# Transformer block with convolution and pooling branches and product-key expert layer

A Trainium2 kernel in raw Bass, and a series of changes to it. Each change is traced through the code, then its result is given.

The kernel drives five engine queues by hand with counting semaphores. The Tensor engine multiplies weight blocks split into a high and a low part, held in two alternating halves of `wHi`, `wLo` and PSUM. Scalar makes the activations and, with Pool's `high_of`, the high parts, Vector and Pool make the low parts, and `raw_used`, `prod_done`, `psum_free` and `gel_free` hand the buffers round. Vector's `search` and `select` pick the top 16 key pairs per head. Some tokens then gather expert rows through Pool, while the others go through 128 dense expert blocks with gates built from one-hot matmuls; `last_norm` sums squares for the closing normalisation.

## The inputs

The reference program's inputs, by name, type and shape:

~~~text
x_prompt: float32 [1, 128, 1024]
x_sample: float32 [1, 512, 1024]
state_rglru: float32 [1, 1, 2, 1024]
c: float32 [1, 1024]
c_ctx: float32 [1024]
norm1_g: float32 [1, 1024]
norm2_g: float32 [1, 1024]
w_mod: float32 [1, 1024, 6144]
b_mod: float32 [1, 6144]
w_in: float32 [1, 1024, 4608]
conv_w: float32 [1, 4, 1024]
conv_b: float32 [1, 1024]
rg_wa: float32 [1, 2, 16, 64, 64]
rg_ba: float32 [1, 2, 1024]
rg_wx: float32 [1, 2, 16, 64, 64]
rg_bx: float32 [1, 2, 1024]
rg_lambda: float32 [1, 2, 1024]
w_up_rnn: float32 [1, 1024, 1024]
pool_w: float32 [1, 4, 128, 128]
pool_b: float32 [1, 512]
pool_scale: float32 [1, 512]
w_up_pool: float32 [1, 512, 1024]
w_o: float32 [1, 1024, 1024]
peer_wq: float32 [1, 1024, 2048]
peer_keys: float32 [1, 8, 2, 128, 128]
peer_u: float32 [1, 16384, 1024]
peer_v: float32 [1, 16384, 1024]
final_g: float32 [1024]
~~~

## The kernel

This version passes the check below. Parts that the changes do not touch are left out, as marked.

~~~python
import concourse.bass as bass
from concourse import mybir
D = 1024
KC = D // 128
TA, TB = 128, 512
T = TA + TB
HALF = T // 2
NT = T // 128
HEADS, TOPK, NKEY = 8, 16, 128
SLOTS = HEADS * TOPK
EPS = 1e-6
RAW, SPL, SBANKS = 4, 2, 2
GAP = 3
W = TA + GAP + TB + 1
WH = W // 2
PADX = 16
PW = PADX + TA + PADX + TB + PADX
BIG = -3.0e38
UR, VR = 8, 4
KS = 64
TD = TB - KS
C0 = TA + KS
U1, U2 = 64, 64
GB = TD // 8
NG = SLOTS + KS * SLOTS // 128
D1 = 80
LAG = 2
CH, CK = 7, 5
PAIRS = 112
V_N1, V_N2, V_BMOD, V_CW, V_CB, V_BA, V_BX, V_LAM, V_PB, V_PS, V_FG, V_ST, V_END = (
    0, 8, 16, 64, 96, 104, 120, 136, 152, 156, 160, 168, 184)
NB = 112
NE = 128
B_U, B_V = NB, NB + NE
# ... lines 35 to 50 left out
def late_rows(b):
    n, over = NG - D1, U2 - LAG
    return range(D1 + b * n // over, D1 + (b + 1) * n // over) if 0 <= b < over else ()
def late_dots(b):
    block = {n: c for c in range(U2) for n in late_rows(c)}
    return [n for n in block if b == (block[n] + 1 if n >= NG - 16 else min(block[n] + LAG, block[NG - 16] + 1))]
# ... lines 57 to 72 left out
G = {p: n for n, p in enumerate(products())}
POS = {p: n for n, p in enumerate(stream())}
TURN = {m: n for n, m in enumerate(list(range(16)) + [m for name, m in stream() if name == "mod" and m >= 16])}
# ... lines 76 to 81 left out
P_U = len(G)
P_V = P_U + NE
N_PAIR = P_U // 2
MODC = 416
def MODB(m):
    return 0 if 30 <= m < 40 else 1
S_H1, S_PB, S_A, S_MG, S_H2, S_END = 0, 8, 12, 20, 28, 36
def hold(eng, sem, value, settled):
    eng.wait_ge(sem, value)
    eng.sem_inc(settled, 1)
class Chain:
    def __init__(self, eng, sem, settled):
        self.eng, self.sem, self.settled, self.total, self.base, self.n, self.looping = eng, sem, settled, 0, 0, 0, False
    def enter(self, i, per):
        if not self.looping:
            self.total, self.looping = self.total + self.n, True
        self.base, self.n, self.per = i * per + self.total, 0, per
    def leave(self, times):
        assert self.n == self.per, (self.n, self.per)
        self.total += times * self.per
        self.base, self.n, self.looping = self.total, 0, False
    def link(self, ins):
        ins.then_inc(self.sem, 1)
        self.n += 1
    def wait(self):
        if isinstance(self.base, int):
            self.eng.wait_ge(self.sem, self.base + self.n)
        else:
            hold(self.eng, self.sem, self.base + self.n, self.settled)
    def step(self, ins):
        self.link(ins)
        self.wait()
def build(nc, xT, posT, cT, vecs_d, iota_d, invc_d, gw_d, pw_d, keys_d, wblk, ublk, u_tab, v_tab, ident_d, iota128_d, gel_d, gate_d, yT, st_out):
    f32, f32r, u32, bf16 = mybir.dt.float32, mybir.dt.float32r, mybir.dt.uint32, mybir.dt.bfloat16
    ALU, ACT, AX = mybir.AluOpType, mybir.ActivationFunctionType, mybir.AxisListType
    ds = bass.ds
    keep = []
    def sb(name, shape, dt=f32):
        g = nc.sbuf_tensor(name, shape, dt)
        t = g.__enter__()
        keep.append(g)
        return t
    def free_to(mark):
        while len(keep) > mark:
            keep.pop().__exit__(None, None, None)
    def sem(name):
        return nc.semaphore(name).__enter__()
# ... lines 129 to 200 left out
    aLo = sb("aLo", [128, KC, T], f32r)
    sga = [sq[:, m % 2, :] if m < 2 or m >= 6 else sgaA[:, m - 2, :] for m in range(KC)]
    free_to(keys_mark)
    keysT = sb("keysT", [128, 16, NKEY])
    qf = [sq[:, 0, :], sq[:, 1, :]]
    S01 = sb("S01", [128, 4, NT * NKEY])
    v16 = sb("v16", [128, 2, 2, TOPK])
    i16 = sb("i16", [128, 3, 2, SLOTS], u32)
    cand = sb("cand", [128, PAIRS])
    cand2 = sb("cand2", [128, PAIRS])
    sw = sb("sw", [128, 2, NKEY])
    i1b = sb("i1b", [128, 2, SLOTS // 2], bf16)
    ab = sb("ab", [128, 2, SLOTS // 2], u32)
    abf = sb("abf", [128, 2, SLOTS // 2])
    CI = sb("CI", [128, 3, SLOTS], u32)
# ... lines 216 to 220 left out
    SC = sb("SC", [128, NT * SLOTS])
# ... lines 222 to 226 left out
    E = sb("E", [128, NG], u32)
    Eg = sb("Eg", [128, 2, 12], u32)
    actv = sb("actv", [128, NG])
    wgt = sb("wgt", [128, NG])
    rows = sb("rows", [128, VR, D])
    late_mark = len(keep)
    accB = sb("accB", [128, D])
    free_to(late_mark)
    ohB = sb("ohB", [128, 2, 4, 128])
    ohA = sb("ohA", [128, 2, 4, 128])
    acc, acc2 = htok, htok2
    P = [nc.psum_tensor(f"P{b}", [128, 2, 512], f32).__enter__() for b in range(4)]
    gate_flat = gate_d.rearrange("(c q) a b -> c (q a b)", c=8)
    gate_in = gate_flat.rearrange("c (p m) -> c p m", p=128)
    gate_out = gate_flat.rearrange("c (p n t) -> c p n t", p=128, n=NKEY)
    x_park = gate_flat[7].rearrange("(p m) -> p m", p=128)[:, 0:KC * T].rearrange("p (k t) -> p k t", k=KC)
    htokP = P[2][:, :, :].rearrange("p a n -> p (a n)")
    iotaP, i1P = P[3][:, 1, 0:16], P[3][:, 1, 16:16 + SLOTS].rearrange("p (a c) -> p a c", a=2)
    iota128P = P[3][:, 1, 16 + SLOTS:144 + SLOTS]
    def row(n):
        return rows[:, n, :] if n < VR else rowsX[:, n - VR, :]
    rrow = P[2][:, :, :].rearrange("p a n -> p (a n)")[:, 0:T]
    last_tiles = ((0, 0), (KS, 128 - KS), (C0, 0), (C0 + 128, 0), (384, KS), (512, 0))
    names = ("x_ld x_pk x_up c_ld pos_ld small_ld keys_ld x_sv x_re tb_ready x_ready ones_ready csig_ready c_ready sq_done sq_used ms_ready std_ready norm_t hA_ready "
             "hF_ready hi_ready lo_ready prod_done xpp_ready pooled_ready poolmm_done py_ready sp_e sp_ready "
             "conv_done gates_done sig_done gates_act dir_done a_ready merged_ready score_done S_ready "
             "head_done scm_ready exp_ready tr_done htok_ready e_ready row_free act_ready gel_ready acc_ready "
             "accT_done x3_ready y_ready y_st st_st st_ready dve_c act_c mod_ready pool_held dve_held "
             "w_hi act_held eg_ready gel_free bank_free gmm_done oh_ready sm_ready tr2_done wf_ready "
             "whi_ready wlo_ready same_ready sum_done hi_first psum_in c32_ready mrow_ready mod_tr rinv_ready rrow_done val_done ctx_ready accS_done pairs_ready ctx_sum first_mm mod_read").split()
    gel_st = [sem(f"gel_st{j}") for j in range(2)]
    gate_st = [sem(f"gate_st{j}") for j in range(2)]
    gs_ld = [sem(f"gs_ld{j}") for j in range(4)]
    gt_ld = [sem(f"gt_ld{j}") for j in range(2)]
    s = {n: sem(n) for n in names}
    raw_ld = [sem(f"raw_ld{j}") for j in range(RAW)]
# ... lines 263 to 267 left out
    def parts_of(m):
        return P[0 if m < 16 else 2 if m < 40 else 1][:, TURN[m] % 2, 0:128]
    def col(j):
        return vecs[:, j:j + 1]
    def vcol(j, n=1):
        return vecs[:, ds(j, n)]
    NSMALL = 5
    def used(eng, name, m):
        pos = POS[name, m]
        eng.wait_ge(raw_used[pos % RAW], pos // RAW)
    def evicted(eng, name, m):
        g = G[name, m]
        eng.wait_ge(psum_free[g % 2], g // 2 + 1)
    def multiplied(eng, name, m):
        eng.wait_ge(s["prod_done"], G[name, m] + 1)
# ... lines 283 to 328 left out
        def value_block(i, j):
            sp_.wait_ge(raw_used[j], i + B_V // RAW - 1)
            sp_.dma_start(raw[:, j, :], v_tab[ds(i * (RAW * 128) + j * 128, 128), :]).then_inc(raw_ld[j], 16)
        def gate_block(i, j):
            sp_.dma_start(gsr[:, j, :], gel_d[ds(i * 4 + j, 1), :, 0:TD].rearrange("a p n -> (a p) n")
                          ).then_inc(gs_ld[j], 16)
        def gate_rows(i, half, n):
            sp_.dma_start(gates4[half][:, :, :, :].rearrange("p c n t -> p c (n t)"),
                          gate_out[0:CK, :, ds(i * 8 + n, 4), :].rearrange("c p n t -> p c (n t)")).then_inc(gt_ld[half], 16)
# ... lines 338 to 377 left out
    def _(pool):
        def high_of(name, m):
            g, n = G[name, m], POS[name, m]
            pool.wait_ge(raw_ld[n % RAW], n // RAW * 16 + 16)
            pool.tensor_copy(wHi[:, g % 2, :], raw[:, n % RAW, :]).then_inc(s["hi_first"], 1)
# ... lines 383 to 392 left out
        def low(i, per, n):
            pool.wait_ge(s["w_hi"], i * per + (P_U + n + 1))
            pool.tensor_tensor(wLo[:, n % 2, :], raw[:, n % 4, :], wHi[:, n % 2, :].bitcast(f32),
                               ALU.subtract).then_inc(raw_used[n % 4], 1)
# ... lines 397 to 401 left out
        def indices(i, per, col, buf, at, n, count, last=True):
            pool.tensor_copy(Eg[:, buf, at:at + n], E[:, ds(col, n)]).then_inc(s["eg_ready"], 1)
            if last:
                hold(pool, s["eg_ready"], i * per + count, s["pool_held"])
        def gather(i, per, free, n, buf, at, tab):
            hold(pool, s["row_free"], i * per + free, s["pool_held"])
            pool.indirect_dma_start(out=row(n), out_offset=None, in_=tab,
                                    in_offset=bass.IndirectOffsetOnAxis(ap=Eg[:, buf, at:at + 1], axis=0)
                                    ).then_inc(row_ld[n], 16)
        for b in range(8):
            low(0, 0, b)
        pool.wait_ge(s["x_pk"], 16)
        pool.wait_ge(s["e_ready"], 1)
        pool.wait_ge(s["row_free"], UR)
        for b in range(8, U1):
            low(0, 0, b)
# ... lines 418 to 421 left out
        for b in range(U2):
            low(0, 0, U1 + b)
            for seq in late_rows(b):
                if seq == SLOTS:
                    pool.wait_ge(s["e_ready"], 2)
                if seq % 8 == 0:
                    indices(0, 0, seq, seq // 8 % 2, 0, 8, seq // 8 + 1)
# ... lines 429 to 435 left out
                indices(i, 4, i * 8 + (SLOTS + half * 4), half, 8, 4, NG // 8 + half * 2 + 2)
                for g in range(8):
                    v = half * 12 + g + g // 2
                    gather(i, 24, NG + UR - VR + v + 1, v % VR, half, g, v_tab)
                    if g % 2 == 1:
                        gather(i, 24, NG + UR - VR + v + 2, (v + 1) % VR, half, 8 + g // 2, v_tab)
        for k in (0, 2):
            pool.wait_ge(s["sq_done"], 2 * KC + k + 2)
            pool.tensor_tensor(hs[:, k, C0:T], hs[:, k, C0:T], hs[:, k + 1, C0:T], ALU.add).then_inc(s["pairs_ready"], 1)
    @block.tensor
    def _(pe):
        def cols(t2, k, h):
            return t2[:, k, h * HALF:(h + 1) * HALF]
        def product(name, m, hi, lo, kk=KC, settled=None):
            g = G[name, m]
# ... lines 451 to 464 left out
        def norm_sum(n):
            pe.wait_ge(s["sq_used"], (n + 1) * KC)
            for h in range(2):
                last = nc.tensor.matmul(P[2][:, h, 0:HALF], ones[:, :], rstd[:, h * HALF:(h + 1) * HALF],
                                        start=True, stop=True)
            last.then_inc(s["sum_done"], 1)
        def modulation_parts(m):
            b = TURN[m]
            pe.wait_ge(s["c32_ready"], 1)
            if m < RAW:
                src, done = raw[:, m, :], s["first_mm"]
# ... lines 476 to 492 left out
        def modulation_turn(m):
            pe.wait_ge(s["same_ready"], 1)
            pe.wait_ge(s["mrow_ready"], TURN[m] + 1)
            nc.tensor.matmul(P[3][:, MODB(m), MODC + m * 2:MODC + m * 2 + 2], mrow[:, TURN[m] % 2, :], same[:, 0:2],
                             start=True, stop=True).then_inc(s["mod_tr"], 1)
# ... lines 498 to 548 left out
        def turn_parts():
            while unturned:
                modulation_turn(unturned.pop(0))
        def modulations(name, m):
            turn_parts()
            for n in after(name, m):
                modulation_parts(n)
                unturned.append(n)
# ... lines 557 to 582 left out
        def scores(i, j):
            evicted(pe, "wq", i * 4 + j)
            if i * 4 + j < 2:
                pe.wait_ge(s["htok_ready"], j + 1)
            pr = 2 + j % 2
            if i * 4 + j >= 2:
                pe.wait_ge(s["S_ready"], i * 4 + j - 1)
            for t in range(NT):
                last = nc.tensor.matmul(P[pr][:, t // 4, (t % 4) * 128:(t % 4 + 1) * 128],
                                        qf[j % 2][:, t * 128:(t + 1) * 128],
                                        keysT[:, ds(i * 4 + j, 1), :].rearrange("p a n -> p (a n)"),
                                        start=True, stop=True)
            last.then_inc(s["score_done"], 1)
        def token_rows(n):
            if n:
                pe.wait_ge(s["mod_read"], 2)
            for k in range(KC):
                c0, c1 = ((0, TA), (TA, C0))[n]
# ... lines 601 to 608 left out
                    product("wq", i * 4 + j + 1, hHi, hLo)
                if i * 4 + j == 0:
                    token_rows(1)
                scores(i, j)
        pe.wait_ge(psum_free[0], N_PAIR)
        def expert_scores(i, n0, j):
            pe.wait_ge(raw_used[j], i + (B_U + n0) // 4)
            pe.wait_ge(s["gel_free"], i * 4 + (n0 + j + 1))
            for k in range(KC):
                for a, (w_, xs) in enumerate(((wHi, (hHi, hLo)), (wLo, (hHi,)))):
                    for b, x_ in enumerate(xs):
                        last = nc.tensor.matmul(P[0][:, j % 2, 0:TD], w_[:, j % 2, k * 128:(k + 1) * 128],
                                                x_[:, k, C0:T], start=(k == 0 and a == 0 and b == 0),
                                                stop=(k == KC - 1 and a == 1))
            last.then_inc(s["prod_done"], 1)
        with pe.Fori(0, U1 // 4 - 1) as i:
            for j in range(4):
                expert_scores(i, 0, j)
        for j in range(3):
            expert_scores(U1 // 4 - 1, 0, j)
        pe.wait_ge(s["sm_ready"], 1)
        for t in range(4):
            for dst, src in ((P[1][:, 0, :], keysel[:, 0, :]), (P[1][:, 1, :], keysel[:, 1, :]), (P[3][:, 0, :], SC)):
                last = nc.tensor.transpose(dst[:, t * 128:(t + 1) * 128], src[:, (t + 1) * 128:(t + 2) * 128],
                                           ident[:, :])
        last.then_inc(s["tr2_done"], 1)
        expert_scores(U1 // 4 - 1, 0, 3)
        def gates_of(i, j):
            for q in range(2):
                pe.wait_ge(s["oh_ready"], i * 8 + (j * 2 + q + 1))
                pe.wait_ge(s["bank_free"], i * 8 + (j * 2 + q + 1))
                for n in range(4):
                    last = nc.tensor.matmul(P[1][:, q, n * 128:(n + 1) * 128], ohB[:, q, n, :], ohA[:, q, n, :],
                                            start=True, stop=True)
                last.then_inc(s["gmm_done"], 1)
        with pe.Fori(0, GB // 4) as i:
            for j in range(4):
                expert_scores(i, U1, j)
                gates_of(i, j)
        with pe.Fori(GB // 4, U2 // 4) as i:
            for j in range(4):
                expert_scores(i, U1, j)
        def context_sums():
            pe.wait_ge(s["acc_ready"], 1)
            pe.wait_ge(s["x3_ready"], 2)
            for k in range(KC):
                last = nc.tensor.transpose(P[0][:, k // 4, (k % 4) * 128:(k % 4 + 1) * 128],
                                           acc[:, k * 128:(k + 1) * 128], ident[:, :])
            last.then_inc(s["accT_done"], 1)
            pe.wait_ge(s["same_ready"], 1)
            pe.wait_ge(s["x3_ready"], 3)
            for k in range(KC):
                last = nc.tensor.matmul(P[1][:, 0, k * KS:(k + 1) * KS], acc2[:, k * 128:(k + 1) * 128], sameK[:, :],
                                        start=True, stop=True)
            last.then_inc(s["accS_done"], 1)
        def last_norm():
            def sums(tile, src, first=False, final=False):
                c0 = last_tiles[tile][0]
                return nc.tensor.matmul(P[1][:, 1, 2 * tile:2 * tile + 2], src[:, c0:c0 + 128], ones[:, 0:2],
                                        start=first, stop=final)
            pe.wait_ge(s["x3_ready"], 4)
            for k in (0, 2, 4, 5, 6, 7):
                if k < 4:
                    pe.wait_ge(s["pairs_ready"], k // 2 + 1)
                else:
                    pe.wait_ge(s["sq_done"], 2 * KC + (k if k < 6 else k + 1) + 1)
                for tile in range(2, 6):
                    sums(tile, hs[:, k, :], first=(k == 0 and tile == 2))
            pe.wait_ge(s["ctx_sum"], 1)
            for tile in range(2):
                last = sums(tile, sq[:, 0, :], final=(tile == 1))
            last.then_inc(s["sum_done"], 1)
            pe.wait_ge(s["rinv_ready"], 1)
            for tile, (c0, skip) in enumerate(last_tiles):
                last = nc.tensor.matmul(rrow[:, c0 + skip:c0 + 128], rinv[:, tile, 0:1].broadcast_to([128, 128]),
                                        ident[:, skip:128], start=True, stop=True)
            last.then_inc(s["rrow_done"], 1)
        def values(i, j, first=False, final=False):
            pe.wait_ge(raw_used[j], i + B_V // 4)
            pe.wait_ge(s["wlo_ready"], i * 4 + (j + 1))
            for k in ((4, 5, 6, 7, 2, 3, 0, 1) if first else range(KC)):
                if first and k == 4:
                    pe.wait_ge(s["act_ready"], 1)
                if first and k == 2:
                    pe.wait_ge(s["bank_free"], 2 + 2 * GB)
                if first and k == 0:
                    pe.wait_ge(s["gel_free"], 2 + NE)
                for a, (w_, xs) in enumerate(((wHi, (wfHi, wfLo)), (wLo, (wfHi,)))):
                    for b, x_ in enumerate(xs):
# ... lines 698 to 700 left out
                if final:
                    last.then_inc(s["val_done"], 1)
                if final and k == 5:
                    context_sums()
# ... lines 705 to 715 left out
    def _(act):
        def actf(out, in_, f, **kw):
            return nc.scalar.activation(out, in_, f, **kw)
# ... lines 719 to 726 left out
        def mod_rows(name, m):
            for n in after(name, m):
                mod_row(n)
# ... lines 730 to 741 left out
        def split(g):
            name, m = products()[g]
            n, kk = POS[name, m], 512 if name == "upp" else D
            act.wait_ge(raw_ld[n % RAW], n // RAW * 16 + 16)
            if g >= 2:
                act.wait_ge(s["prod_done"], g - 1)
            actf(wHi[:, g % 2, 0:kk], raw[:, n % RAW, 0:kk], ACT.Copy).then_inc(s["w_hi"], 1)
        def w_hi(p, j, use, sl):
            act.wait_ge(raw_ld[j], use * 16 + 16)
            act.wait_ge(s["prod_done"], p - 1)
            actf(wHi[:, sl, :], raw[:, j, :], ACT.Copy).then_inc(s["w_hi"], 1)
        def his(n0, n, dst, src, ready, r0):
            with act.Fori(0, n) as k:
                act.wait_ge(ready, k + (r0 + 1))
                actf(dst[:, ds(k, 1), :], src[:, ds(k, 1), :], ACT.Copy).then_inc(s["hi_ready"], 1)
# ... lines 757 to 791 left out
        def halves(t2):
            return t2.rearrange("p (h n) -> p h n", h=2)
# ... lines 794 to 837 left out
        def upp_out(m):
            g = G["upp", m]
            split(g + 2)
            multiplied(act, "upp", m)
            actf(halves(tb[:, m, :]), P[g % 2][:, :, 0:HALF], ACT.Copy).then_inc(psum_free[g % 2], 1)
# ... lines 843 to 849 left out
        def out_of(name, m):
            {"xr": xr_out, "yr": yr_out, "gb": gb_out, "ga": ga_out, "upp": upp_out}[name](m)
# ... lines 852 to 894 left out
        def merged_hi(k):
            act.wait_ge(s["merged_ready"], k + 1)
            actf(hHi[:, k, :], hs[:, k, :], ACT.Copy).then_inc(s["hi_ready"], 1)
# ... lines 898 to 920 left out
        def s_out(j):
            act.wait_ge(s["score_done"], j + 1)
            pr = 2 + j % 2
            S_ = score_of(j)
            actf(S_[:, 0:512], P[pr][:, 0, :], ACT.Copy)
            actf(S_[:, 512:640], P[pr][:, 1, 0:128], ACT.Copy).then_inc(s["S_ready"], 1)
        def token_rows(n):
            act.wait_ge(s["tr_done"], n + 1)
# ... lines 929 to 938 left out
                q_out(j + 1)
            if j == 0:
                token_rows(1)
            s_out(j)
        act.wait_ge(s["S_ready"], 16)
        actf(htokP, htok[:, :], ACT.Copy)
        actf(iota128P, iota128[:, :], ACT.Copy)
        actf(iotaP, iota16[:, :], ACT.Copy).then_inc(s["psum_in"], 1)
        def gelu_out(i, n0, j):
            h = j % 2
            jj = (j + 2) % 4
            w_hi(i * 4 + (P_U + n0 + j + 2), jj, i + ((B_U + n0 + j + 2) // 4), h)
            act.wait_ge(s["prod_done"], i * 4 + (P_U + n0 + j + 1))
            if not (isinstance(i, int) and i * 4 + n0 + j < 2):
                act.wait_ge(gel_st[h], i * 32 + (n0 + j) // 2 * 16)
            actf(gel[:, h, :], P[0][:, h, 0:TD], ACT.Gelu_apprx_tanh).then_inc(s["gel_free"], 1)
            act.wait_ge(s["gel_free"], i * 4 + (n0 + j + 3))
            act.dma_start(gel_d[ds(i * 4 + (n0 + j), 1), :, 0:TD].rearrange("a p n -> (a p) n"), gel[:, h, :]
                          ).then_inc(gel_st[h], 16)
# ... lines 958 to 962 left out
        act.wait_ge(s["scm_ready"], 1)
        actf(SC[:, :], SCm, ACT.Exp).then_inc(s["exp_ready"], 1)
        for j in range(4):
            gelu_out(U1 // 4 - 1, 0, j)
        def value_halves(i, j):
            if not (isinstance(i, int) and j < 2):
                w_hi(i * 4 + (P_V + j), j, i + B_V // 4, j % 2)
            act.wait_ge(s["wf_ready"], i * 4 + (j + 1))
            act.wait_ge(s["prod_done"], i * 4 + (P_V + j - 1))
            actf(wfHi[j % 2][:, :], wf[j % 2][:, :], ACT.Copy).then_inc(s["whi_ready"], 1)
        def gate_block(ib, j, half, off):
            gelu_out(ib, U1, j)
            for q in range(2):
                act.wait_ge(s["gmm_done"], ib * 8 + (j * 2 + q + 1))
                dst = stage[:, half, :, ds(off + q * 4, 4)].rearrange("p n t -> p t n")
                actf(dst, P[1][:, q, :].rearrange("p (t n) -> p t n", t=4), ACT.Copy).then_inc(s["bank_free"], 1)
        def gates_of_chunk(c):
            half = (c + 1) % 2
            if c >= 2:
                act.wait_ge(gate_st[half], c // 2 * 16)
            if c < CK:
                with act.Fori(0, 2) as i:
                    for j in range(4):
                        gate_block(i + c * 2, j, half, i * 32 + j * 8)
                act.wait_ge(s["bank_free"], c * 16 + 18)
                act.dma_start(gate_in[c, :, :], stage[:, half, :, :].rearrange("p n t -> p (n t)")
                              ).then_inc(gate_st[half], 16)
            else:
                for b in range(8):
                    gate_block(c * 2 + b // 4, b % 4, half, b * 8)
        for c in range(CH):
            gates_of_chunk(c)
        for b in range(GB, U2):
            if b == U2 - 1:
                value_halves(0, 0)
            gelu_out(b // 4, U1, b % 4)
        act.wait_ge(s["act_ready"], 1)
        actf(wgt[:, :], actv[:, :], ACT.Gelu_apprx_tanh).then_inc(s["gel_ready"], 1)
        for j in range(1, 4):
            value_halves(0, j)
        with act.Fori(1, NE // 4) as i:
            for j in range(4):
                value_halves(i, j)
        for k in range(KC):
            if k == 6:
                act.wait_ge(s["ctx_ready"], 1)
                actf(hs[:, :, 0:C0], x2[:, :, 0:C0], ACT.Square).then_inc(s["sq_done"], 1)
            act.wait_ge(s["x3_ready"], k + 1)
            actf(hs[:, k, C0:T], x2[:, k, C0:T], ACT.Square).then_inc(s["sq_done"], 1)
        act.wait_ge(s["ms_ready"], 3)
        actf(rinv[:, :, :], rinv[:, :, :], ACT.Sqrt).then_inc(s["std_ready"], 1)
    @block.vector
    def _(dve):
        V = nc.vector
        ch = Chain(dve, s["dve_c"], s["dve_held"])
        def los(n0, n, dst, hi, src):
            with dve.Fori(0, n) as k:
                dve.wait_ge(s["hi_ready"], k + (n0 + 1))
                V.tensor_tensor(dst[:, ds(k, 1), :], src[:, ds(k, 1), :], hi[:, ds(k, 1), :].bitcast(f32),
                                ALU.subtract).then_inc(s["lo_ready"], 1)
        def mods(m0, cnt):
            dve.wait_ge(s["mod_tr"], m0 + cnt)
            for g in range(2):
                ch.link(V.tensor_tensor(mod[:, m0:m0 + cnt, g], P[3][:, MODB(m0), MODC + 2 * m0 + g:MODC + 2 * (m0 + cnt):2],
                                        vecs[:, V_BMOD + m0:V_BMOD + m0 + cnt], ALU.add))
            ch.wait()
        def scale(dst, m_sc, vg, ready):
            for g in range(2):
                last = V.scalar_tensor_tensor(out=dst[:, :, g], in0=mod[:, m_sc:m_sc + KC, g], scalar=1.0,
                                              in1=vecs[:, vg:vg + KC], op0=ALU.add, op1=ALU.mult)
            last.then_inc(ready, 1)
# ... lines 1034 to 1041 left out
        def mean_square(n):
            dve.wait_ge(s["sum_done"], n + 1)
            V.tensor_scalar(rstd[:, :].rearrange("p (h n) -> p h n", h=2), P[2][:, :, 0:HALF], 1.0 / D, EPS,
                            ALU.mult, ALU.add).then_inc(s["ms_ready"], 1)
        def inv_std(n):
            dve.wait_ge(s["std_ready"], n + 1)
            ch.step(V.reciprocal(rstd[:, :], rstd[:, :]))
# ... lines 1049 to 1104 left out
        def pooled_low(m):
            dve.wait_ge(s["hi_ready"], S_PB + m + 1)
            V.tensor_tensor(pbLo[:, m, :], pyf[:, :], pbHi[:, m, :].bitcast(f32), ALU.subtract
                            ).then_inc(s["lo_ready"], 1)
# ... lines 1109 to 1148 left out
        def flat(t3):
            return t3[:, :, :].rearrange("p h n -> p (h n)")
# ... lines 1151 to 1176 left out
        def pooled_gate(m):
            evicted(dve, "gb", m)
            evicted(dve, "upp", m)
            V.tensor_tensor(tb[:, m, :], tb[:, m, :], sgb[:, m % 2, :], ALU.mult).then_inc(s["tb_ready"], 1)
# ... lines 1181 to 1199 left out
        def merged_low(k):
            dve.wait_ge(s["hi_ready"], S_MG + k + 1)
            V.tensor_tensor(hLo[:, k, :], hs[:, k, :], hHi[:, k, :].bitcast(f32), ALU.subtract
                            ).then_inc(s["lo_ready"], 1)
        for m in range(KC):
# ... lines 1205 to 1209 left out
            evicted(dve, "upr", m)
            V.tensor_tensor(hs[:, m, :], hs[:, m, :], tb[:, m, :], ALU.add).then_inc(s["merged_ready"], 1)
            if m >= 3:
                merged_low(m - 3)
# ... lines 1214 to 1237 left out
        keysel4 = keysel[:, :, :].rearrange("p a (t c) -> p a t c", t=NT)
        def scores_of(h, t, p):
            return score_of(2 * h + p)[:, t * NKEY:(t + 1) * NKEY]
        def place(h, t, k0):
            c = t * SLOTS + h * TOPK + k0
            return SC[:, c:c + 8]
        def search(n, now, before):
            if now is not None:
                h, t = now
                v, ix = v16[:, n % 2, :, :], i16[:, t % 3, :, h * TOPK:(h + 1) * TOPK]
                for p in range(2):
                    last = V.max(v[:, p, 0:8], scores_of(h, t, p))
            if before is not None:
                hb, tb_ = before
                cx = CI[:, tb_ % 3, hb * TOPK:(hb + 1) * TOPK]
                last = V.max(place(hb, tb_, 0), cand[:, :])
            ch.step(last)
            if now is not None:
                for p in range(2):
                    V.max_index(ix[:, p, 0:8], v[:, p, 0:8], scores_of(h, t, p))
                for p in range(2):
                    last = V.match_replace(sw[:, p, :], v[:, p, 0:8], scores_of(h, t, p), BIG)
            if before is not None:
                V.max_index(cx[:, 0:8], place(hb, tb_, 0), cand[:, :])
                last = V.match_replace(cand2[:, :], place(hb, tb_, 0), cand[:, :], BIG)
            ch.step(last)
            if now is not None:
                for p in range(2):
                    last = V.max(v[:, p, 8:16], sw[:, p, :])
            if before is not None:
                last = V.max(place(hb, tb_, 8), cand2[:, :])
            ch.step(last)
            if now is not None:
                for p in range(2):
                    last = V.max_index(ix[:, p, 8:16], v[:, p, 8:16], sw[:, p, :])
            if before is not None:
                last = V.max_index(cx[:, 8:16], place(hb, tb_, 8), cand2[:, :])
            if now is not None:
                for (a0, a1, bs, c0) in ((0, 4, TOPK, 0), (4, TOPK, 4, 64)):
                    na = a1 - a0
                    last = V.tensor_tensor(cand[:, c0:c0 + na * bs].rearrange("p (a b) -> p a b", a=na),
                                           v[:, 0, a0:a1].unsqueeze(2).broadcast_to([128, na, bs]),
                                           v[:, 1, 0:bs].unsqueeze(1).broadcast_to([128, na, bs]), ALU.add)
            ch.step(last)
        def dots(i, per, n, vec):
            if isinstance(i, int) and i * per + n >= NG - 16:
                n = i * per + n
                i, b, uses = 0, n % VR, (NG - 16) // UR + (n - NG + 16) // VR
            else:
                b, uses = n % UR, n // UR
            dve.wait_ge(row_ld[b], i * (per // UR * 16) + (uses * 16 + 16))
            V.scalar_tensor_tensor(out=row(b), in0=row(b), scalar=1.0, in1=vec,
                                   op0=ALU.mult, op1=ALU.mult, accum_out=actv[:, ds(i * per + n, 1)]
                                   ).then_inc(s["row_free"], 1)
        dotted = [0, 0]
        def early_dots(n):
            for _ in range(min(n, dotted[1] - dotted[0])):
                dots(0, 0, dotted[0], htokP)
                dotted[0] += 1
        def select(t, h0, h1):
            n = (h1 - h0) * TOPK
            c, abn, abfn, ohn = CI[:, t % 3, h0 * TOPK:h1 * TOPK], ab[:, :, 0:n], abf[:, :, 0:n], oh[:, :, 0:n * TOPK]
            i1, io = (i1b, iota16[:, :]) if t == 0 else (i1P, iotaP)
            ch.link(V.tensor_copy(i1[:, :, 0:n], i16[:, t % 3, :, h0 * TOPK:h1 * TOPK]))
            ch.link(V.tensor_copy(abfn[:, 0, :], c))
            ch.step(V.tensor_scalar(abn[:, 0, :], c, 3, None, ALU.bitwise_and))
            ch.step(V.tensor_copy(abfn[:, 1, :], abn[:, 0, :]))
            ch.step(V.tensor_tensor(abfn[:, 1, :], abfn[:, 0, :], abfn[:, 1, :], ALU.subtract))
            ch.step(V.tensor_scalar(abfn[:, 1, :], abfn[:, 1, :], 3.0, -192.0, ALU.mult, ALU.add))
            ch.step(V.scalar_tensor_tensor(out=abfn[:, 1, :], in0=abfn[:, 0, :], scalar=64.0, in1=abfn[:, 1, :],
                                           op0=ALU.is_ge, op1=ALU.mult))
            ch.step(V.tensor_tensor(abn[:, 1, :], abfn[:, 0, :], abfn[:, 1, :], ALU.add))
            early_dots(1)
            V.tensor_scalar(abn[:, 0, :], abn[:, 1, :], 4, None, ALU.logical_shift_right)
            ch.step(V.tensor_scalar(abn[:, 1, :], abn[:, 1, :], 15, None, ALU.bitwise_and))
            ch.step(V.tensor_copy(abfn, abn))
            early_dots(1)
            o3 = ohn.rearrange("p a (k b) -> p a k b", b=TOPK)
            ch.step(V.tensor_tensor(o3, abfn.unsqueeze(3).broadcast_to([128, 2, n, TOPK]),
                                    io.unsqueeze(1).unsqueeze(1).broadcast_to([128, 2, n, TOPK]), ALU.is_equal))
            early_dots(1)
            for p in range(2):
                o4 = ohn[:, p, :].rearrange("p (h k b) -> p h k b", k=TOPK, b=TOPK)
                i4 = i1[:, p, 0:n].rearrange("p (h b) -> p h b", b=TOPK).unsqueeze(2).broadcast_to(
                    [128, h1 - h0, TOPK, TOPK])
                ins = V.tensor_tensor(o4, o4, i4, ALU.mult)
            ch.step(ins)
            early_dots(1)
            for p in range(2):
                ins = V.tensor_reduce(keysel4[:, p, t, h0 * TOPK:h1 * TOPK], ohn[:, p, :].rearrange("p (c b) -> p c b", b=TOPK),
                                      AX.X, ALU.add)
            ins.then_inc(s["head_done"], 1)
            early_dots(1)
# ... lines 1331 to 1344 left out
        for n, unit in enumerate(units + [None]):
# ... lines 1346 to 1350 left out
            if before is not None:
# ... lines 1352 to 1357 left out
                if hb == HEADS - 1 and tb_ < 2:
                    row_numbers(tb_, selects)
                    if tb_ == 0:
                        dve.wait_ge(s["psum_in"], 1)
                        dve.sem_inc(s["row_free"], UR)
                    else:
# ... lines 1364 to 1374 left out
        V.tensor_tensor(sc3, sc3, den[:, :].unsqueeze(2).broadcast_to([128, NT * HEADS, TOPK]), ALU.mult
                        ).then_inc(s["sm_ready"], 1)
        dotted[1] = D1 - 6
        early_dots(6)
        dve.wait_ge(s["sm_ready"], 1)
        for g in range(128 // KS):
            last = V.tensor_copy(SC2[g * KS:(g + 1) * KS, :], SC[0:KS, SLOTS + g * KS:SLOTS + (g + 1) * KS])
        ch.step(last)
        dve.wait_ge(s["tr2_done"], 1)
        V.tensor_copy(keysel[:, :, TA:T], P[1][:, :, :])
        ch.step(V.tensor_copy(SC[:, TA:T], P[3][:, 0, :]))
        def low(i, per, prod, n):
            dve.wait_ge(s["w_hi"], i * per + (prod + n + 1))
            V.tensor_tensor(wLo[:, n % 2, :], raw[:, n % 4, :], wHi[:, n % 2, :].bitcast(f32), ALU.subtract
                            ).then_inc(raw_used[n % 4], 1)
        def one_hots(b):
            for q in range(2):
                if b:
                    dve.wait_ge(s["gmm_done"], b * 2 + q - 1)
                c = C0 + b * 8 + q * 4
                V.tensor_tensor(ohB[:, q, :, :], iota128P.unsqueeze(1).broadcast_to([128, 4, 128]),
                                keysel[:, 1, c:c + 4].unsqueeze(2).broadcast_to([128, 4, 128]), ALU.is_equal)
                for n in range(4):
                    last = V.tensor_scalar(ohA[:, q, n, :], iota128[:, :], keysel[:, 0, c + n:c + n + 1],
                                           SC[:, c + n:c + n + 1], ALU.is_equal, ALU.mult)
                last.then_inc(s["oh_ready"], 1)
        def late_dot(n):
            if n == SLOTS:
                dve.wait_ge(s["row_free"], UR + SLOTS)
                ch.step(V.tensor_copy(htokP, htok2[:, :]))
            dots(0, 0, n, htokP)
        dotted[1] = D1
        early_dots(6)
        for b in range(U2):
            if b < GB:
                one_hots(b)
            for n in late_dots(b):
                late_dot(n)
        dve.wait_ge(s["row_free"], NG + UR)
        dve.sem_inc(s["act_ready"], 1)
        dve.wait_ge(s["bank_free"], 2 + 2 * GB)
        def start_sums():
            V.memset(accB[:, :], 0.0)
            V.memset(acc2[:, :], 0.0)
            ch.link(V.memset(acc[:, :], 0.0))
        def row_weights():
            dve.wait_ge(s["gel_ready"], 1)
            V.tensor_tensor(wgt[:, SLOTS:NG], wgt[:, SLOTS:NG], SC2[:, :], ALU.mult)
            ch.step(V.tensor_tensor(wgt[:, 0:SLOTS], wgt[:, 0:SLOTS], SC[:, 0:SLOTS], ALU.mult))
# ... lines 1424 to 1428 left out
        def weighs(i, c):
            weigh(i, c + c // 2, acc if c % 2 == 0 else accB, wgt[:, ds(i * 16 + c, 1)])
            if c % 2 == 1:
                weigh(i, c + c // 2 + 1, acc2, wgt[:, ds(i * 8 + (SLOTS + c // 2), 1)])
        def expert_weights(i, final=False):
            for j in range(16):
                half = j // 4 % 2
                if j % 4 == 0:
                    dve.wait_ge(gt_ld[half], i * 32 + (j // 8 * 16 + 16))
                dve.wait_ge(gs_ld[j % 4], i * 64 + (j // 4 * 16 + 16))
                if isinstance(i, int) and i == 0 and j == 1:
# ... lines 1440 to 1443 left out
                V.tensor_tensor(wf[j % 2][:, cut:TD].rearrange("p (c t) -> p c t", c=2),
                                stage[:, :, ds(i * 16 + j, 1), :].rearrange("p c a t -> p c (a t)"),
                                gsr[:, j % 4, cut:TD].rearrange("p (c t) -> p c t", c=2), ALU.mult
                                ).then_inc(s["wf_ready"], 1)
                if final:
                    for c in range(j - 3 + min(j // 4, 3), j - 2 + min((j + 1) // 4, 3)):
# ... lines 1450 to 1452 left out
                low(i, 16, P_V, j)
                dve.wait_ge(s["whi_ready"], i * 16 + (j + 1))
                V.tensor_tensor(wfLo[j % 2][:, :], wf[j % 2][:, :], wfHi[j % 2][:, :].bitcast(f32), ALU.subtract
                                ).then_inc(s["wlo_ready"], 1)
                if isinstance(i, int) and i == 0 and j == 0:
                    start_sums()
# ... lines 1459 to 1467 left out
        def latent_out(k):
            dve.wait_ge(s["val_done"], k + 1)
            V.scalar_tensor_tensor(out=x2[:, k, C0:T], in0=P[k // 2][:, k % 2, 0:TD], scalar=mod[:, 40 + k, 1:2],
                                   in1=x2[:, k, C0:T], op0=ALU.mult, op1=ALU.add).then_inc(s["x3_ready"], 1)
        for k in range(6):
            latent_out(k)
        dve.wait_ge(s["accT_done"], 1)
        for k in range(KC):
            V.scalar_tensor_tensor(out=x2[:, k, 0:TA], in0=P[0][:, k // 4, (k % 4) * 128:(k % 4 + 1) * 128],
                                   scalar=mod[:, 40 + k, 0:1], in1=x2[:, k, 0:TA], op0=ALU.mult, op1=ALU.add)
        dve.wait_ge(s["accS_done"], 1)
        for k in range(KC):
            last = V.scalar_tensor_tensor(out=x2[:, k, TA:C0], in0=P[1][:, 0, k * KS:(k + 1) * KS],
                                          scalar=mod[:, 40 + k, 1:2], in1=x2[:, k, TA:C0], op0=ALU.mult, op1=ALU.add)
        last.then_inc(s["ctx_ready"], 1)
        for k in range(6, KC):
            latent_out(k)
        dve.wait_ge(s["sq_done"], 2 * KC + 7)
        V.tensor_reduce(sq[:, 0, 0:C0], hs[:, :, 0:C0].rearrange("p k c -> p c k"), AX.X, ALU.add).then_inc(s["ctx_sum"], 1)
        dve.wait_ge(s["sum_done"], 3)
        V.tensor_scalar(rinv[:, :, :].rearrange("p t a -> p (t a)"), P[1][:, 1, 0:12], 1.0 / D, EPS,
                        ALU.mult, ALU.add).then_inc(s["ms_ready"], 1)
        dve.wait_ge(s["std_ready"], 3)
        V.reciprocal(rinv[:, :, :], rinv[:, :, :]).then_inc(s["rinv_ready"], 1)
        dve.wait_ge(s["rrow_done"], 1)
        for k in range(KC):
            V.scalar_tensor_tensor(out=hs[:, k, :], in0=x2[:, k, :], scalar=vecs[:, V_FG + k:V_FG + k + 1], in1=rrow,
                                   op0=ALU.mult, op1=ALU.mult).then_inc(s["y_ready"], 1)
    block.__exit__(None, None, None)
def layout(inputs):
# ... lines 1498 to 1500 left out
    def feat(v, n):
        return v.reshape(n, 128).T
    def blocks(w, order=None):
        K, M = w.shape
        b = w.reshape(K // 128, 128, M // 128, 128).transpose(2, 1, 0, 3).reshape(M // 128, 128, K)
        return b
# ... lines 1507 to 1511 left out
    cc = np.tile(np.arange(gridw, dtype=np.float32), TB // gridw)
# ... lines 1513 to 1549 left out
def kernel(**inputs):
# ... lines 1551 to 1556 left out
    args = [nc.dram_tensor("in_" + n, a.shape, f32, kind="ExternalInput").ap() for n, a in arrays.items()]
    args.append(nc.dram_tensor("gel_scratch", (NE, 128, TB), f32, kind="Internal").ap())
    args.append(nc.dram_tensor("gate_scratch", (NE, 128, TB), f32, kind="Internal").ap())
    args.append(nc.dram_tensor("yT", (128, KC, T), f32, kind="ExternalOutput").ap())
    args.append(nc.dram_tensor("st", (128, 2, KC), f32, kind="ExternalOutput").ap())
# ... lines 1562 to 1567 left out
~~~

## The check

Each version is built for the chip and then run in the instruction-level simulator with its race detector on. The run must end, and the outputs must be finite and agree with the reference within bounds. A version can fail by a data race (a PSUM bank conflict among them), a semaphore race, a deadlock, NaN or inf, wrong values, a read of memory that it has not written, or a refusal by the build. The simulator fills memory that was never written with NaN and refuses most reads of bytes that still belong to an earlier tile.

## Change 1, to the kernel above

This one passes the check and is taken as given; a later change starts from it.

~~~diff
--- before.py
+++ after.py
@@ -612,12 +612,13 @@
                 scores(i, j)
         pe.wait_ge(psum_free[0], N_PAIR)
         def expert_scores(i, n0, j):
-            pe.wait_ge(raw_used[j], i + (B_U + n0) // 4)
+            h = (n0 + j) % 2
+            pe.wait_ge(raw_used[(n0 + j) % 4], i + (B_U + n0 + j) // 4)
             pe.wait_ge(s["gel_free"], i * 4 + (n0 + j + 1))
             for k in range(KC):
                 for a, (w_, xs) in enumerate(((wHi, (hHi, hLo)), (wLo, (hHi,)))):
                     for b, x_ in enumerate(xs):
-                        last = nc.tensor.matmul(P[0][:, j % 2, 0:TD], w_[:, j % 2, k * 128:(k + 1) * 128],
+                        last = nc.tensor.matmul(P[0][:, h, 0:TD], w_[:, h, k * 128:(k + 1) * 128],
                                                 x_[:, k, C0:T], start=(k == 0 and a == 0 and b == 0),
                                                 stop=(k == KC - 1 and a == 1))
             last.then_inc(s["prod_done"], 1)
~~~

## Change 2, to the kernel above

~~~diff
--- before.py
+++ after.py
@@ -942,8 +942,7 @@
             s_out(j)
         act.wait_ge(s["S_ready"], 16)
         actf(htokP, htok[:, :], ACT.Copy)
-        actf(iota128P, iota128[:, :], ACT.Copy)
-        actf(iotaP, iota16[:, :], ACT.Copy).then_inc(s["psum_in"], 1)
+        actf(iota128P, iota128[:, :], ACT.Copy).then_inc(s["psum_in"], 1)
         def gelu_out(i, n0, j):
             h = j % 2
             jj = (j + 2) % 4
@@ -1241,6 +1240,7 @@
         def place(h, t, k0):
             c = t * SLOTS + h * TOPK + k0
             return SC[:, c:c + 8]
+        dotted = [0, 0]
         def search(n, now, before):
             if now is not None:
                 h, t = now
~~~

The change drops the Scalar copy of `iota16` into `iotaP`, moves the `psum_in` increment to the `iota128P` copy, and adds a binding of `dotted` before `search`. Two things are to be checked: whether `iotaP` holds the values of `iota16` when `select` reads it for `t` above 0, and whether `early_dots` and the later `dotted[1]` assignments share one counter.

`iotaP` is `P[3][:, 1, 0:16]`, and the removed `actf(iotaP, iota16[:, :], ACT.Copy)` was what put `iota16` there. The same columns are a target of `scores`: for odd `j`, `t` of 4 writes `P[3][:, 1, 0:128]`. Score 15 has `j` 3, so after `S_ready` of 16 these columns hold its products for token tile 4. `psum_in` now follows the `iota128P` copy, which fills columns 144 to 271 only.

For `t` above 0 `select` takes `io` from `iotaP` and tests `abfn`, integers 0 to 15, for `is_equal` against those real-valued scores. The one-hots come out empty, their product with `i1` is zero, and `tensor_reduce` leaves 0 in `keysel4` where key numbers belong. Tile 0 takes `iota16[:, :]` and stays right.

`dotted` is bound twice in one function body. The later `dotted = [0, 0]` replaces the first before `early_dots` is called, so `early_dots` and each `dotted[1]` assignment share one list. The 512 tokens of tiles 1 to 4 use the wrong experts.

Verdict: it gives wrong values.

Result: the version gave wrong values.

~~~text
output 0 (1, 128, 1024): relative error 2.346e-06 (under 2e-2 is asked for); farthest at (0, 24, 303): -140.51019287109375 for -140.51124572753906
output 1 (1, 512, 1024): relative error 8.025e-01 (under 2e-2 is asked for); farthest at (0, 6, 546): 119.79093170166016 for -124.19021606445312
output 2 (1, 1, 2, 1024): relative error 1.693e-06 (under 2e-2 is asked for); farthest at (0, 0, 1, 511): -8.919751167297363 for -8.919710159301758
~~~

## Change 3, on top of change 1

~~~diff
--- before.py
+++ after.py
@@ -22,6 +22,7 @@
 C0 = TA + KS
 U1, U2 = 64, 64
 GB = TD // 8
+G0 = U1 + 1
 NG = SLOTS + KS * SLOTS // 128
 D1 = 80
 LAG = 2
@@ -232,8 +233,8 @@
     late_mark = len(keep)
     accB = sb("accB", [128, D])
     free_to(late_mark)
-    ohB = sb("ohB", [128, 2, 4, 128])
-    ohA = sb("ohA", [128, 2, 4, 128])
+    pairs = sb("pairs", [128, 2, 2, 4, 128])
+    ohA, ohB = pairs[:, :, 0, :, :], pairs[:, :, 1, :, :]
     acc, acc2 = htok, htok2
     P = [nc.psum_tensor(f"P{b}", [128, 2, 512], f32).__enter__() for b in range(4)]
     gate_flat = gate_d.rearrange("(c q) a b -> c (q a b)", c=8)
@@ -252,7 +253,7 @@
              "conv_done gates_done sig_done gates_act dir_done a_ready merged_ready score_done S_ready "
              "head_done scm_ready exp_ready tr_done htok_ready e_ready row_free act_ready gel_ready acc_ready "
              "accT_done x3_ready y_ready y_st st_st st_ready dve_c act_c mod_ready pool_held dve_held "
-             "w_hi act_held eg_ready gel_free bank_free gmm_done oh_ready sm_ready tr2_done wf_ready "
+             "w_hi act_held eg_ready gel_free bank_free gmm_done oh_made oh_ready sm_ready tr2_done wf_ready "
              "whi_ready wlo_ready same_ready sum_done hi_first psum_in c32_ready mrow_ready mod_tr rinv_ready rrow_done val_done ctx_ready accS_done pairs_ready ctx_sum first_mm mod_read").split()
     gel_st = [sem(f"gel_st{j}") for j in range(2)]
     gate_st = [sem(f"gate_st{j}") for j in range(2)]
@@ -439,9 +440,11 @@
                     gather(i, 24, NG + UR - VR + v + 1, v % VR, half, g, v_tab)
                     if g % 2 == 1:
                         gather(i, 24, NG + UR - VR + v + 2, (v + 1) % VR, half, 8 + g // 2, v_tab)
-        for k in (0, 2):
-            pool.wait_ge(s["sq_done"], 2 * KC + k + 2)
-            pool.tensor_tensor(hs[:, k, C0:T], hs[:, k, C0:T], hs[:, k + 1, C0:T], ALU.add).then_inc(s["pairs_ready"], 1)
+        for k in range(1, 5):
+            pool.wait_ge(s["sq_done"], 2 * KC + k + 1)
+            if k > 1:
+                pool.wait_ge(s["pairs_ready"], k - 1)
+            pool.tensor_tensor(hs[:, 0, C0:T], hs[:, 0, C0:T], hs[:, k, C0:T], ALU.add).then_inc(s["pairs_ready"], 1)
     @block.tensor
     def _(pe):
         def cols(t2, k, h):
@@ -642,13 +645,14 @@
                     last = nc.tensor.matmul(P[1][:, q, n * 128:(n + 1) * 128], ohB[:, q, n, :], ohA[:, q, n, :],
                                             start=True, stop=True)
                 last.then_inc(s["gmm_done"], 1)
+        for n in range(U1, G0):
+            expert_scores(0, n, 0)
         with pe.Fori(0, GB // 4) as i:
             for j in range(4):
-                expert_scores(i, U1, j)
+                expert_scores(i, G0, j)
                 gates_of(i, j)
-        with pe.Fori(GB // 4, U2 // 4) as i:
-            for j in range(4):
-                expert_scores(i, U1, j)
+        for n in range(G0 + GB, NE):
+            expert_scores(0, n, 0)
         def context_sums():
             pe.wait_ge(s["acc_ready"], 1)
             pe.wait_ge(s["x3_ready"], 2)
@@ -668,13 +672,13 @@
                 return nc.tensor.matmul(P[1][:, 1, 2 * tile:2 * tile + 2], src[:, c0:c0 + 128], ones[:, 0:2],
                                         start=first, stop=final)
             pe.wait_ge(s["x3_ready"], 4)
-            for k in (0, 2, 4, 5, 6, 7):
-                if k < 4:
-                    pe.wait_ge(s["pairs_ready"], k // 2 + 1)
+            for k in (5, 0, 6, 7):
+                if k == 0:
+                    pe.wait_ge(s["pairs_ready"], 4)
                 else:
                     pe.wait_ge(s["sq_done"], 2 * KC + (k if k < 6 else k + 1) + 1)
                 for tile in range(2, 6):
-                    sums(tile, hs[:, k, :], first=(k == 0 and tile == 2))
+                    sums(tile, hs[:, k, :], first=(k == 5 and tile == 2))
             pe.wait_ge(s["ctx_sum"], 1)
             for tile in range(2):
                 last = sums(tile, sq[:, 0, :], final=(tile == 1))
@@ -946,8 +950,8 @@
         actf(iota128P, iota128[:, :], ACT.Copy)
         actf(iotaP, iota16[:, :], ACT.Copy).then_inc(s["psum_in"], 1)
         def gelu_out(i, n0, j):
-            h = j % 2
-            jj = (j + 2) % 4
+            h = (n0 + j) % 2
+            jj = (n0 + j + 2) % 4
             w_hi(i * 4 + (P_U + n0 + j + 2), jj, i + ((B_U + n0 + j + 2) // 4), h)
             act.wait_ge(s["prod_done"], i * 4 + (P_U + n0 + j + 1))
             if not (isinstance(i, int) and i * 4 + n0 + j < 2):
@@ -1407,8 +1411,8 @@
         dotted[1] = D1
         early_dots(6)
         for b in range(U2):
-            if b < GB:
-                one_hots(b)
+            if 0 <= U1 + b - G0 < GB:
+                one_hots(U1 + b - G0)
             for n in late_dots(b):
                 late_dot(n)
         dve.wait_ge(s["row_free"], NG + UR)
@@ -1484,7 +1488,9 @@
         for k in range(6, KC):
             latent_out(k)
         dve.wait_ge(s["sq_done"], 2 * KC + 7)
-        V.tensor_reduce(sq[:, 0, 0:C0], hs[:, :, 0:C0].rearrange("p k c -> p c k"), AX.X, ALU.add).then_inc(s["ctx_sum"], 1)
+        ch.step(V.tensor_tensor(hs[:, 0:4, 0:C0], hs[:, 0:4, 0:C0], hs[:, 4:8, 0:C0], ALU.add))
+        ch.step(V.tensor_tensor(hs[:, 0:2, 0:C0], hs[:, 0:2, 0:C0], hs[:, 2:4, 0:C0], ALU.add))
+        V.tensor_tensor(sq[:, 0, 0:C0], hs[:, 0, 0:C0], hs[:, 1, 0:C0], ALU.add).then_inc(s["ctx_sum"], 1)
         dve.wait_ge(s["sum_done"], 3)
         V.tensor_scalar(rinv[:, :, :].rearrange("p t a -> p (t a)"), P[1][:, 1, 0:12], 1.0 / D, EPS,
                         ALU.mult, ALU.add).then_inc(s["ms_ready"], 1)
~~~

The change runs gate blocks one expert later on the Tensor engine through `G0`, packs `ohA` and `ohB` into `pairs`, and reorders the final norm's sums. Two things are to be checked: whether the orders of `expert_scores`, `gates_of`, `gate_block` and `one_hots` satisfy their mutual waits without a cycle, and whether `last_norm` and `ctx_sum` count every squared block of `hs` exactly once.

`GB` is 56. The Tensor engine runs expert 64, then for each block B expert 65 + B and `gates_of` B, then experts 121 to 127: 1 + 56 + 7, all 64. Scalar's `gate_block` B runs `gelu_out` of 64 + B, then empties block B. `gel_free` ends at `2 + NE`, two ahead, so `expert_scores` of e, waiting for e + 1, needs Gelu e - 2. Expert 65 + B needs Gelu 63 + B, and its own high part copied just before that Gelu, from Scalar's block B - 1; Gelu 64 + B needs the product just before `gates_of` B - 1. `gates_of` B needs `bank_free` from block B - 1 and `one_hots(B)`, which waits for `gmm_done` of block B - 1. Vector reaches `one_hots(B)` after `late_dots(B)`, whose rows come from Pool trips up to B - 1. Each wait points back, so no cycle closes.

Pool adds blocks 1 to 4 into block 0, with a `pairs_ready` wait between adds. `last_norm` reads block 0 at a count of 4, and 5, 6 and 7 by their own `sq_done`; `first` sits on 5, the new first. For `ctx_sum`, columns `0:C0` fold 8 to 4 to 2 to 1 behind `ch.step`. Every block counts once.

Verdict: it passes the check.

Result: the version passed the check.

## Change 4, on top of change 3

~~~diff
--- before.py
+++ after.py
@@ -254,7 +254,7 @@
              "head_done scm_ready exp_ready tr_done htok_ready e_ready row_free act_ready gel_ready acc_ready "
              "accT_done x3_ready y_ready y_st st_st st_ready dve_c act_c mod_ready pool_held dve_held "
              "w_hi act_held eg_ready gel_free bank_free gmm_done oh_made oh_ready sm_ready tr2_done wf_ready "
-             "whi_ready wlo_ready same_ready sum_done hi_first psum_in c32_ready mrow_ready mod_tr rinv_ready rrow_done val_done ctx_ready accS_done pairs_ready ctx_sum first_mm mod_read").split()
+             "whi_ready wlo_ready same_ready sum_done hi_first psum_in c32_ready mrow_ready mod_tr rinv_ready rrow_done val_done ctx_ready accS_done pairs_ready ctx_sum yB_ready first_mm mod_read").split()
     gel_st = [sem(f"gel_st{j}") for j in range(2)]
     gate_st = [sem(f"gate_st{j}") for j in range(2)]
     gs_ld = [sem(f"gs_ld{j}") for j in range(4)]
@@ -975,12 +975,21 @@
             act.wait_ge(s["wf_ready"], i * 4 + (j + 1))
             act.wait_ge(s["prod_done"], i * 4 + (P_V + j - 1))
             actf(wfHi[j % 2][:, :], wf[j % 2][:, :], ACT.Copy).then_inc(s["whi_ready"], 1)
-        def gate_block(ib, j, half, off):
-            gelu_out(ib, U1, j)
+        def weigh_pairs(ib, j):
+            for q in range(2):
+                act.wait_ge(s["oh_made"], ib * 8 + (j * 2 + q + 1))
+                for n in range(4):
+                    last = actf(ohA[:, q, n, :], ohA[:, q, n, :], ACT.Copy,
+                                scale=SC[:, ds(ib * 32 + (C0 + j * 8 + q * 4 + n), 1)])
+                last.then_inc(s["oh_ready"], 1)
+        def gate_block(ib, j, half, off, final=False):
+            gelu_out(ib, G0, j)
             for q in range(2):
                 act.wait_ge(s["gmm_done"], ib * 8 + (j * 2 + q + 1))
                 dst = stage[:, half, :, ds(off + q * 4, 4)].rearrange("p n t -> p t n")
                 actf(dst, P[1][:, q, :].rearrange("p (t n) -> p t n", t=4), ACT.Copy).then_inc(s["bank_free"], 1)
+            if not final:
+                weigh_pairs(ib, j + 1)
         def gates_of_chunk(c):
             half = (c + 1) % 2
             if c >= 2:
@@ -994,13 +1003,16 @@
                               ).then_inc(gate_st[half], 16)
             else:
                 for b in range(8):
-                    gate_block(c * 2 + b // 4, b % 4, half, b * 8)
+                    gate_block(c * 2 + b // 4, b % 4, half, b * 8, final=(c * 8 + b == GB - 1))
+        for n in range(U1, G0):
+            gelu_out(0, n, 0)
+        weigh_pairs(0, 0)
         for c in range(CH):
             gates_of_chunk(c)
-        for b in range(GB, U2):
-            if b == U2 - 1:
+        for n in range(G0 + GB, NE):
+            if n == NE - 1:
                 value_halves(0, 0)
-            gelu_out(b // 4, U1, b % 4)
+            gelu_out(0, n, 0)
         act.wait_ge(s["act_ready"], 1)
         actf(wgt[:, :], actv[:, :], ACT.Gelu_apprx_tanh).then_inc(s["gel_ready"], 1)
         for j in range(1, 4):
@@ -1397,12 +1409,9 @@
                 if b:
                     dve.wait_ge(s["gmm_done"], b * 2 + q - 1)
                 c = C0 + b * 8 + q * 4
-                V.tensor_tensor(ohB[:, q, :, :], iota128P.unsqueeze(1).broadcast_to([128, 4, 128]),
-                                keysel[:, 1, c:c + 4].unsqueeze(2).broadcast_to([128, 4, 128]), ALU.is_equal)
-                for n in range(4):
-                    last = V.tensor_scalar(ohA[:, q, n, :], iota128[:, :], keysel[:, 0, c + n:c + n + 1],
-                                           SC[:, c + n:c + n + 1], ALU.is_equal, ALU.mult)
-                last.then_inc(s["oh_ready"], 1)
+                V.tensor_tensor(pairs[:, q, :, :, :], iota128P.unsqueeze(1).unsqueeze(1).broadcast_to([128, 2, 4, 128]),
+                                keysel[:, :, c:c + 4].unsqueeze(3).broadcast_to([128, 2, 4, 128]), ALU.is_equal
+                                ).then_inc(s["oh_made"], 1)
         def late_dot(n):
             if n == SLOTS:
                 dve.wait_ge(s["row_free"], UR + SLOTS)
~~~

The change builds both one-hots in one Vector instruction and moves the multiplication of `ohA` by `SC` to the Scalar engine, in `weigh_pairs`. Two things are to be checked: whether `oh_made`, `oh_ready` and `gmm_done` keep each half of `pairs` from being read or overwritten early, and whether `weigh_pairs` can always reach its `oh_made` count without a cycle through `gelu_out`, `late_dots` and Pool.

For block B and half `q`, `one_hots` fills both one-hots in one instruction and raises `oh_made` to 2B + q + 1. `weigh_pairs` waits for that number, scales `ohA` by `SC` columns `C0` + 8B + 4q + n, and raises `oh_ready` to 2B + q + 1, which `gates_of` awaits; `ohB` is covered by the same chain. Vector refills half `q` for B + 1 at `gmm_done` of 2B + q + 1, after the matmuls that read it, themselves after the scaling.

Scalar reaches `weigh_pairs` of B + 1 after `gelu_out` of 65 + B, whose product precedes `gates_of` B, and after emptying block B, so that `gmm_done` count stands. Vector calls `one_hots(B + 1)` in trip B + 2, after `late_dots(B + 1)`, whose rows come from Pool trips up to B. Pool's `low` in trip B needs the high half of expert 64 + B, copied in `gelu_out` of 62 + B; `gather` waits for `row_free`, raised by earlier dots. `final` at block 55 skips a 57th weighing. No circle forms.

Verdict: it passes the check.

Result: the version passed the check.
